# First attention layer: compressed-branch output matmul moved after the other branches and widened to 128 rows; value-product block order, a staging buffer count and a persistent padded score tile

A Trainium2 kernel in Tile, reviewed for correctness before it was run.

## The reference

~~~python
import jax
import jax.numpy as jnp
from jax import lax
import numpy as np
D_MODEL = 1024
BATCH = 1
SEQ = 256
DEPTH = 2
HEAD_DIM = 64
N_HEADS = D_MODEL // HEAD_DIM
MIX_WIDTH = N_HEADS * HEAD_DIM
N_MIXERS = 3
Q_BLOCK = 128
ROPE_THETA = 10000.0
EPS = 1e-6
NEG_INF = -1e30
BIG = 1e30
SCALE = HEAD_DIM ** -0.5
NSA_KV_HEADS = 4
NSA_CMP_LEN = 32
NSA_CMP_STRIDE = 16
NSA_SLC_LEN = 64
NSA_TOPK = 16
NSA_WINDOW = 512
NSA_Q_BLOCK = 64
A_IN = MIX_WIDTH + 6 * NSA_KV_HEADS * HEAD_DIM + 3 * N_HEADS + MIX_WIDTH
SWA_KV_HEADS = 2
SWA_WINDOW = 128
B_IN = MIX_WIDTH + 2 * SWA_KV_HEADS * HEAD_DIM + MIX_WIDTH
C_IN = 3 * MIX_WIDTH + N_HEADS + MIX_WIDTH
kernel_name = 'hybrid_nsa_swasink_fox_trunk'
def layer_counts():
    return tuple(len(range(m, DEPTH, N_MIXERS)) for m in range(N_MIXERS))
def rms_norm(x, gain):
    xf = x.astype(jnp.float32)
    y = xf * lax.rsqrt(jnp.mean(xf * xf, axis=-1, keepdims=True) + EPS)
    return (y * gain.astype(jnp.float32)).astype(x.dtype)
def rope(x, positions):
    half = HEAD_DIM // 2
    inv_freq = ROPE_THETA ** (-jnp.arange(half, dtype=jnp.float32) * 2.0 / HEAD_DIM)
    ang = positions.astype(jnp.float32)[:, :, None, None] * inv_freq
    cos, sin = jnp.cos(ang), jnp.sin(ang)
    xf = x.astype(jnp.float32)
    x1, x2 = xf[..., :half], xf[..., half:]
    return jnp.concatenate([x1 * cos - x2 * sin, x2 * cos + x1 * sin], axis=-1).astype(x.dtype)
def split_heads(t, n):
    b, s, _ = t.shape
    return t.reshape(b, s, n, HEAD_DIM)
def q_groups(q, g):
    b, s, h, d = q.shape
    return q.reshape(b, s, g, h // g, d).transpose(0, 2, 3, 1, 4)
def kv_groups(k):
    return k.transpose(0, 2, 1, 3)
def merge_blocks(o):
    n, b, g, r, qb, d = o.shape
    return o.transpose(1, 0, 4, 2, 3, 5).reshape(b, n * qb, g * r * d)
def masked_softmax(s, mask):
    p = jax.nn.softmax(jnp.where(mask, s, NEG_INF), axis=-1)
    return jnp.where(mask, p, 0.0)
def sink_softmax(s, mask, sink):
    s = jnp.where(mask, s, NEG_INF)
    m = jnp.maximum(jnp.max(s, axis=-1, keepdims=True), sink)
    e = jnp.exp(s - m)
    return e / (jnp.sum(e, axis=-1, keepdims=True) + jnp.exp(sink - m))
def window_attend(qb, k_pad, v_pad, q0, t, window, sink=None):
    span = qb.shape[3] + window
    kb = lax.dynamic_slice_in_dim(k_pad, q0, span, axis=2)
    vb = lax.dynamic_slice_in_dim(v_pad, q0, span, axis=2)
    s_pos = q0 - window + jnp.arange(span)
    diff = t[:, None] - s_pos[None, :]
    mask = (diff >= 0) & (diff < window) & (s_pos[None, :] >= 0)
    s = jnp.einsum('bgrqd,bgkd->bgrqk', qb, kb).astype(jnp.float32) * SCALE
    p = masked_softmax(s, mask) if sink is None else sink_softmax(s, mask, sink)
    return jnp.einsum('bgrqk,bgkd->bgrqd', p.astype(vb.dtype), vb)
def nsa_mixer(h, positions, w_in, q_gain, k_gain, cmp_pos, cmp_w1, cmp_w2, w_out):
    b, s, _ = h.shape
    g = NSA_KV_HEADS
    kvd = g * HEAD_DIM
    sizes = [MIX_WIDTH] + [kvd] * 6 + [3 * N_HEADS]
    q, kc, vc, ks, vs, kw, vw, gl, z = jnp.split(h @ w_in, np.cumsum(sizes).tolist(), axis=-1)
    q = q_groups(rope(rms_norm(split_heads(q, N_HEADS), q_gain), positions), g)
    n_cmp = (s - NSA_CMP_LEN) // NSA_CMP_STRIDE + 1
    cmp_idx = np.arange(n_cmp)[:, None] * NSA_CMP_STRIDE + np.arange(NSA_CMP_LEN)[None, :]
    kc = kv_groups(rope(split_heads(kc, g), positions))
    vc = kv_groups(split_heads(vc, g))
    def compress(t, pos_emb, w1, w2):
        blocks = t[:, :, cmp_idx] + pos_emb
        flat = blocks.reshape(b, g, n_cmp, NSA_CMP_LEN * HEAD_DIM)
        return jax.nn.gelu(flat @ w1) @ w2
    k_cmp = rms_norm(compress(kc, cmp_pos[0], cmp_w1[0], cmp_w2[0]), k_gain[0])
    v_cmp = compress(vc, cmp_pos[1], cmp_w1[1], cmp_w2[1])
    cmp_end = jnp.asarray(cmp_idx[:, -1])
    n_blk = s // NSA_SLC_LEN
    top_n = min(NSA_TOPK, n_blk)
    slc_start = np.arange(n_blk) * NSA_SLC_LEN
    ov = np.minimum(cmp_idx[:, -1][:, None], slc_start[None, :] + NSA_SLC_LEN - 1) - np.maximum(cmp_idx[:, 0][:, None], slc_start[None, :]) + 1
    overlap = jnp.asarray(np.clip(ov, 0, None) / NSA_CMP_LEN, jnp.float32)
    k_slc = kv_groups(rope(rms_norm(split_heads(ks, g), k_gain[1]), positions)).reshape(b, g, n_blk, NSA_SLC_LEN, HEAD_DIM)
    v_slc = kv_groups(split_heads(vs, g)).reshape(b, g, n_blk, NSA_SLC_LEN, HEAD_DIM)
    blk_ids = jnp.arange(n_blk)
    gather = jax.vmap(jax.vmap(lambda blocks, ids: blocks[ids]))
    pad = ((0, 0), (0, 0), (NSA_WINDOW, 0), (0, 0))
    k_win = jnp.pad(kv_groups(rope(rms_norm(split_heads(kw, g), k_gain[2]), positions)), pad)
    v_win = jnp.pad(kv_groups(split_heads(vw, g)), pad)
    def block_fn(i):
        q0 = i * NSA_Q_BLOCK
        t = q0 + jnp.arange(NSA_Q_BLOCK)
        qb = lax.dynamic_slice_in_dim(q, q0, NSA_Q_BLOCK, axis=3)
        sc = jnp.einsum('bgrqd,bgcd->bgrqc', qb, k_cmp).astype(jnp.float32) * SCALE
        pc = masked_softmax(sc, cmp_end[None, :] <= t[:, None])
        o_cmp = jnp.einsum('bgrqc,bgcd->bgrqd', pc.astype(v_cmp.dtype), v_cmp)
        imp = jnp.einsum('bgrqc,cn->bgqn', pc, overlap)
        cur = t // NSA_SLC_LEN
        forced = (blk_ids[None, :] == 0) | (blk_ids[None, :] == cur[:, None]) | (blk_ids[None, :] == cur[:, None] - 1)
        imp = jnp.where(forced, BIG, jnp.where(blk_ids[None, :] > cur[:, None], NEG_INF, imp))
        _, sel = lax.top_k(imp, top_n)
        k_sel = gather(k_slc, sel).reshape(b, g, NSA_Q_BLOCK, top_n * NSA_SLC_LEN, HEAD_DIM)
        v_sel = gather(v_slc, sel).reshape(b, g, NSA_Q_BLOCK, top_n * NSA_SLC_LEN, HEAD_DIM)
        pos_sel = (sel[..., None] * NSA_SLC_LEN + jnp.arange(NSA_SLC_LEN)).reshape(b, g, NSA_Q_BLOCK, top_n * NSA_SLC_LEN)
        ss = jnp.einsum('bgrqd,bgqkd->bgrqk', qb, k_sel).astype(jnp.float32) * SCALE
        ps = masked_softmax(ss, (pos_sel <= t[:, None])[:, :, None])
        o_slc = jnp.einsum('bgrqk,bgqkd->bgrqd', ps.astype(v_sel.dtype), v_sel)
        o_win = window_attend(qb, k_win, v_win, q0, t, NSA_WINDOW)
        return o_cmp, o_slc, o_win
    o_cmp, o_slc, o_win = lax.map(block_fn, jnp.arange(s // NSA_Q_BLOCK))
    gates = jax.nn.sigmoid(gl.astype(jnp.float32)).reshape(b, s, 3, N_HEADS, 1).astype(h.dtype)
    o = (gates[:, :, 0] * merge_blocks(o_cmp).reshape(b, s, N_HEADS, HEAD_DIM)
         + gates[:, :, 1] * merge_blocks(o_slc).reshape(b, s, N_HEADS, HEAD_DIM)
         + gates[:, :, 2] * merge_blocks(o_win).reshape(b, s, N_HEADS, HEAD_DIM))
    return (o.reshape(b, s, MIX_WIDTH) * jax.nn.silu(z)) @ w_out
def swa_sink_mixer(h, positions, w_in, q_gain, k_gain, sinks, w_out):
    b, s, _ = h.shape
    g = SWA_KV_HEADS
    kvd = g * HEAD_DIM
    q, k, v, z = jnp.split(h @ w_in, np.cumsum([MIX_WIDTH, kvd, kvd]).tolist(), axis=-1)
    q = q_groups(rope(rms_norm(split_heads(q, N_HEADS), q_gain), positions), g)
    pad = ((0, 0), (0, 0), (SWA_WINDOW, 0), (0, 0))
    k = jnp.pad(kv_groups(rope(rms_norm(split_heads(k, g), k_gain), positions)), pad)
    v = jnp.pad(kv_groups(split_heads(v, g)), pad)
    sink = sinks.astype(jnp.float32).reshape(1, g, N_HEADS // g, 1, 1)
    def block_fn(i):
        q0 = i * Q_BLOCK
        t = q0 + jnp.arange(Q_BLOCK)
        qb = lax.dynamic_slice_in_dim(q, q0, Q_BLOCK, axis=3)
        return window_attend(qb, k, v, q0, t, SWA_WINDOW, sink)
    o = merge_blocks(lax.map(block_fn, jnp.arange(s // Q_BLOCK)))
    return (o * jax.nn.silu(z)) @ w_out
def fox_mixer(h, w_in, forget_bias, q_gain, k_gain, w_out):
    b, s, _ = h.shape
    q, k, v, fl, z = jnp.split(h @ w_in, np.cumsum([MIX_WIDTH] * 3 + [N_HEADS]).tolist(), axis=-1)
    q = q_groups(rms_norm(split_heads(q, N_HEADS), q_gain), N_HEADS)
    k = kv_groups(rms_norm(split_heads(k, N_HEADS), k_gain))
    v = kv_groups(split_heads(v, N_HEADS))
    log_f = jax.nn.log_sigmoid(fl.astype(jnp.float32) + forget_bias.astype(jnp.float32))
    cum = jnp.cumsum(log_f, axis=1).transpose(0, 2, 1)
    s_pos = jnp.arange(s)
    def block_fn(i):
        q0 = i * Q_BLOCK
        t = q0 + jnp.arange(Q_BLOCK)
        qb = lax.dynamic_slice_in_dim(q, q0, Q_BLOCK, axis=3)
        cq = lax.dynamic_slice_in_dim(cum, q0, Q_BLOCK, axis=2)
        decay = cq[:, :, None, :, None] - cum[:, :, None, None, :]
        sc = jnp.einsum('bgrqd,bgkd->bgrqk', qb, k).astype(jnp.float32) * SCALE + decay
        p = masked_softmax(sc, s_pos[None, :] <= t[:, None])
        return jnp.einsum('bgrqk,bgkd->bgrqd', p.astype(v.dtype), v)
    o = merge_blocks(lax.map(block_fn, jnp.arange(s // Q_BLOCK)))
    return (o * jax.nn.silu(z)) @ w_out
def setup_inputs(seed: int = 0) -> dict:
    key = jax.random.key(seed)
    keys = iter(jax.random.split(key, 32))
    n_a, n_b, n_c = layer_counts()
    def nrm(shape, scale):
        return scale * jax.random.normal(next(keys), shape, jnp.float32)
    def gain(shape):
        return 1.0 + nrm(shape, 0.02)
    cmp_flat = NSA_CMP_LEN * HEAD_DIM
    return {
        'x': nrm((BATCH, SEQ, D_MODEL), 1.0),
        'positions': jnp.broadcast_to(jnp.arange(SEQ, dtype=jnp.int32), (BATCH, SEQ)),
        'norm_gains': gain((DEPTH, D_MODEL)),
        'a_w_in': nrm((n_a, D_MODEL, A_IN), D_MODEL ** -0.5),
        'a_q_gain': gain((n_a, HEAD_DIM)),
        'a_k_gain': gain((n_a, 3, HEAD_DIM)),
        'a_cmp_pos': nrm((n_a, 2, NSA_CMP_LEN, HEAD_DIM), 0.1),
        'a_cmp_w1': nrm((n_a, 2, cmp_flat, HEAD_DIM), cmp_flat ** -0.5),
        'a_cmp_w2': nrm((n_a, 2, HEAD_DIM, HEAD_DIM), HEAD_DIM ** -0.5),
        'a_w_out': nrm((n_a, MIX_WIDTH, D_MODEL), MIX_WIDTH ** -0.5),
        'b_w_in': nrm((n_b, D_MODEL, B_IN), D_MODEL ** -0.5),
        'b_q_gain': gain((n_b, HEAD_DIM)),
        'b_k_gain': gain((n_b, HEAD_DIM)),
        'b_sinks': nrm((n_b, N_HEADS), 0.5),
        'b_w_out': nrm((n_b, MIX_WIDTH, D_MODEL), MIX_WIDTH ** -0.5),
        'c_w_in': nrm((n_c, D_MODEL, C_IN), D_MODEL ** -0.5),
        'c_forget_bias': 4.0 + nrm((n_c, N_HEADS), 0.5),
        'c_q_gain': gain((n_c, HEAD_DIM)),
        'c_k_gain': gain((n_c, HEAD_DIM)),
        'c_w_out': nrm((n_c, MIX_WIDTH, D_MODEL), MIX_WIDTH ** -0.5),
    }
def reference(x, positions, norm_gains, a_w_in, a_q_gain, a_k_gain, a_cmp_pos, a_cmp_w1, a_cmp_w2, a_w_out,
              b_w_in, b_q_gain, b_k_gain, b_sinks, b_w_out,
              c_w_in, c_forget_bias, c_q_gain, c_k_gain, c_w_out):
    for i in range(DEPTH):
        j = i // N_MIXERS
        h = rms_norm(x, norm_gains[i])
        mixer = i % N_MIXERS
        if mixer == 0:
            y = nsa_mixer(h, positions, a_w_in[j], a_q_gain[j], a_k_gain[j], a_cmp_pos[j],
                          a_cmp_w1[j], a_cmp_w2[j], a_w_out[j])
        elif mixer == 1:
            y = swa_sink_mixer(h, positions, b_w_in[j], b_q_gain[j], b_k_gain[j], b_sinks[j], b_w_out[j])
        else:
            y = fox_mixer(h, c_w_in[j], c_forget_bias[j], c_q_gain[j], c_k_gain[j], c_w_out[j])
        x = x + y
    return x
_drawn_inputs = setup_inputs
def setup_inputs(seed=0):
    import zlib
    import numpy as np
    out = dict(_drawn_inputs(seed))
    spreads = {}
    factors = {'norm_gains': 7.527,
     'a_q_gain': 8.0,
     'a_k_gain': 8.0,
     'a_cmp_pos': 4.287,
     'b_q_gain': 8.0,
     'b_k_gain': 8.0,
     'b_sinks': 62.347}
    for name, (base, spread) in spreads.items():
        noise = np.random.default_rng([zlib.crc32(name.encode()), seed]).standard_normal(out[name].shape)
        drawn = base * np.exp(spread * noise) if base else spread * noise
        out[name] = jnp.asarray(drawn.astype(out[name].dtype))
    for name, factor in factors.items():
        out[name] = (out[name] * factor).astype(out[name].dtype)
    return out
~~~

## The kernel before

This version passed the check below.

Parts that the change does not touch are left out, as marked.

~~~python
from contextlib import ExitStack
import numpy as np
import concourse.bass as bass
import concourse.tile as tile
from concourse import mybir
from concourse.masks import make_identity
from concourse._compat import with_exitstack
F32 = mybir.dt.float32
F32R = mybir.dt.float32r
BF = mybir.dt.bfloat16
I32 = mybir.dt.int32
AF = mybir.ActivationFunctionType
ALU = mybir.AluOpType
AX = mybir.AxisListType
PSUM = bass.MemoryType.PSUM
T = 256
D = 1024
HD = 64
NH = 16
EPS = 1e-6
NEG = -1e30
HP, HPZ, HPS, HPT, HPQ, HPF = 200, 200, 0, 100, 0, 0
RSC, QLO = 'p', 'd'
WPS = ('d', 'd', 'd', 'd', 'd', 'd', 'd', 'd', 'd')
PHASES = (4, 13, 23, 29, 37, 43, 49, 55)
PSC0 = 'dp'
PSC1 = 'pp'
PSL = 'pppd'
SQE = 'aaaa'
RSK, KLO = 'p', 'dp'
OZH, QHI, KHI = 'a', 'a', 'a'
KTM = 'pd'
ZE = 'dp'
OZL, RTE, SSE = 'd', 'p', 'd'
NQS, NW1, NWARM, NRAW, NWHL, NP, NPT = 2, 4, 13, 5, 5, 11, 3
TWO_PI_1 = 6.28125
TWO_PI_2 = float((np.float32(2 * np.pi - 6.28125).view(np.int32) & np.int32(-4096)).view(np.float32))
TWO_PI_3 = float(np.float32(2 * np.pi - 6.28125 - TWO_PI_2))
INV_2PI = float(np.float32(1.0 / (2 * np.pi)))
MAGIC = 12582912.0
PI_LOW = 3.1415925
class Pool:
    def __init__(self, eng):
        self.eng = eng
    def tensor_tensor(self, out, a, b, op):
        self.eng.tensor_tensor(out, a, b, op=op)
    def tensor_scalar(self, out, a, s0, s1, op0, op1=None):
        if op1 is None:
            s1, op1 = 1.0, ALU.mult
        self.eng.tensor_scalar(out, a, s0, s1, op0=op0, op1=op1)
    def memset(self, out, value):
        self.eng.memset(out, value)
    def tensor_copy(self, out, a):
        self.eng.tensor_scalar(out, a, 1.0, 1.0, op0=ALU.mult, op1=ALU.mult)
def swap_halves(ap, n):
    p, h, d = ap.ap
    return bass.AP(tensor=ap.tensor, offset=ap.offset + 32, ap=[list(p), list(h), [-32, 2], [1, 32]])
def halves(ap):
    return ap.rearrange("p n (a b) -> p n a b", a=2)
@with_exitstack
def tile_hybrid_trunk(ctx: ExitStack, tc: tile.TileContext, x, positions, norm_gains, a_w_in, a_cmp_pos,
                      a_cmp_w2, a_w_out, b_w_in, b_w_out, small, cmp_w1, out):
    nc = tc.nc
    pool = Pool(nc.gpsimd)
    ENG = {'d': nc.vector, 'p': pool}
    xd = x[0]
    outd = out[0]
    awi, awo, bwi, bwo = a_w_in[0], a_w_out[0], b_w_in[0], b_w_out[0]
    const = ctx.enter_context(tc.tile_pool(name="const", bufs=1))
    wpool = ctx.enter_context(tc.tile_pool(name="wpool", bufs=NWHL))
    work = ctx.enter_context(tc.tile_pool(name="work", bufs=2))
    ps_s = ctx.enter_context(tc.tile_pool(name="ps_s", bufs=2, space=PSUM))
    ps_t = ctx.enter_context(tc.tile_pool(name="ps_t", bufs=2, space=PSUM))
    ps_a = ctx.enter_context(tc.tile_pool(name="ps_a", bufs=1, space=PSUM))
    def bank(name, tag="s"):
        return ps_s.tile([128, 512], F32, name=name, tag=tag)
    def banks(name, tag="acc"):
        return [bank(f"{name}{h}", tag) for h in range(2)]
    def mm(o, l, r, start, stop):
        nc.tensor.matmul(o, lhsT=l, rhs=r, start=start, stop=stop)
    warm = work.tile([128, 256], BF, name="warm", tag="sq", bufs=1)
    nc.gpsimd.memset(warm, 0.0)
    def warm_up(n):
        pw = bank("pw", "acc")
        for i in range(n):
            mm(pw[:, 0:256], warm[:, 0:128], warm, True, True)
    def load_x(name):
        xt = work.tile([128, 2, D], F32, name=name, tag="big", bufs=1)
# ... lines 89 to 93 left out
    WHS = ('aap', 'a', 'aad', 'aad', 'a', 'a', 'a', 'a', 'a')
    PTE = 'a'
# ... lines 96 to 100 left out
    def load_raw(w, k0, nk, c0, n, step=None):
        raw = wpool.tile([128, nk, n], F32, name="wraw", tag="wraw", bufs=NRAW)
# ... lines 103 to 106 left out
    def split_w(raw, step=None):
        wh = wpool.tile(list(raw.shape), F32R, name="wh", tag="wh")
        wl = wpool.tile(list(raw.shape), F32R, name="wl", tag="wl")
        with tc.high_priority(offset=HP if nload[0] >= NLOW else 0):
            hp_ = WHS[sum(nload[0] >= n for n in PHASES)]
            for k in range(0, raw.shape[1], step or raw.shape[1]):
                ks = slice(k, k + (step or raw.shape[1]))
                copy_to(hp_[nload[0] % len(hp_)], wh[:, ks], raw[:, ks])
            pat = WPS[sum(nload[0] >= n for n in PHASES)]
            eng = pat[nload[0] % len(pat)]
            nload[0] += 1
            cut = {'d': raw.shape[1], 'p': 0, 'b': raw.shape[1] // 2}[eng]
# ... lines 119 to 127 left out
    xt0 = work.tile([128, 2, D], F32, name="x", tag="big", bufs=1)
    xh = [xt0[:, h] for h in range(2)]
    grows = work.tile([16, 128], F32, name="grows", tag="rt2")
    posi = const.tile([128, 2], I32, name="posi")
    sm = work.tile([128, 432], F32, name="sm", tag="zt", bufs=1)
    first_w = []
    FK = 1
    def early(c):
# ... lines 136 to 142 left out
        elif c == "m":
            nc.sync.dma_start(sm, bass.AP(tensor=small.tensor, offset=small.offset, ap=[[0, 128], [1, 432]]))
        else:
            n = len(first_w)
            first_w.append(load_raw(awi, 2 * n, 2, 1024, 512, 1 if n < FK else None))
    for c in 'acgwbdmpww':
        early(c)
    warm_up(NWARM)
    ident0 = work.tile([128, 128], F32, name="ident0", tag="rt1")
    make_identity(nc, ident0)
    identr = const.tile([128, 128], F32R, name="identr")
    nc.vector.tensor_copy(identr, ident0)
    ident = identr.bitcast(F32)
    gT = const.tile([128, 16], F32, name="gT")
    pg = ps_t.tile([128, 16], F32, name="pg", tag="pt")
    nc.tensor.transpose(pg, grows, ident[0:16, 0:16])
    nc.vector.tensor_copy(gT, pg)
    mask = const.tile([128, 512], F32, name="mask")
    cmask = const.tile([128, 2, 16], F32, name="cmask")
    valid = const.tile([128, 1], F32, name="valid")
    hmask = const.tile([64, 4], F32, name="hmask")
    def make_masks():
        nc.gpsimd.memset(mask, 0.0)
        nc.gpsimd.memset(cmask, 0.0)
        for c in (128, 384):
            nc.gpsimd.affine_select(out=mask[:, c:c + 128], in_=mask[:, c:c + 128], pattern=[[-1, 128]],
                                    compare_op=ALU.is_ge, fill=NEG, base=0, channel_multiplier=1)
        nc.gpsimd.affine_select(out=mask[:, 0:128], in_=mask[:, 0:128], pattern=[[1, 128]], compare_op=ALU.is_gt, fill=NEG,
                                base=0, channel_multiplier=-1)
        nc.gpsimd.affine_select(out=cmask, in_=cmask, pattern=[[128, 2], [-16, 16]], compare_op=ALU.is_ge, fill=NEG,
                                base=-31, channel_multiplier=1)
        nc.gpsimd.memset(valid, 1.0)
        nc.gpsimd.affine_select(out=valid, in_=valid, pattern=[[0, 1]], compare_op=ALU.is_ge, fill=0.0, base=-31,
                                channel_multiplier=1)
        nc.gpsimd.memset(hmask, 0.5)
        nc.gpsimd.affine_select(out=hmask, in_=hmask, pattern=[[-16, 4]], compare_op=ALU.is_ge, fill=0.0, base=0,
                                channel_multiplier=1)
        nc.gpsimd.affine_select(out=hmask, in_=hmask, pattern=[[16, 4]], compare_op=ALU.is_ge, fill=0.0, base=15,
                                channel_multiplier=-1)
    halfpi = const.tile([128, 1], F32, name="halfpi")
    nc.gpsimd.memset(halfpi, float(np.pi / 2))
    mhalf = const.tile([128, 1], F32, name="mhalf")
    nc.gpsimd.memset(mhalf, -0.5)
    def rsqrt(dst, src, a, b):
        shape = list(src.shape)
        m = work.tile(shape, F32, name="rs_m", tag="rs_m")
        y = work.tile(shape, F32, name="rs_y", tag="rs_y")
        t = work.tile(shape, F32, name="rs_t", tag="rs_t")
# ... lines 191 to 197 left out
    def row_rsqrt(dst, s0, s1, a):
        ss = work.tile(list(dst.shape), F32, name="rs_h", tag="rs_h")
        nc.vector.tensor_tensor(ss, s0, s1, op=ALU.add)
        rsqrt(dst, ss, a, EPS)
    def split(hi, lo, src, first, second):
        copy_to(first, hi, src)
        ENG[second].tensor_tensor(lo, src, hi.bitcast(F32), op=ALU.subtract)
    GE = 'ad'
    def norm_transpose(xt, layer, hT, h, ns=(0, 1)):
        for n in ns:
            pt = ps_t.tile([128, 4, 128], F32, name="ptn", tag="pt")
            for k in range(4):
                nc.tensor.transpose(pt[:, k], xt[:, (4 * n + k) * 128:(4 * n + k + 1) * 128], ident)
            for k in range(4):
                kk = 4 * n + k
                gk = gT[:, 8 * layer + kk:8 * layer + kk + 1]
                hi = hT[:, 0, kk, h * 128:(h + 1) * 128]
                if GE[kk % len(GE)] == 'a':
                    nc.scalar.activation(hi, pt[:, k], AF.Copy, scale=gk)
                else:
                    nc.vector.tensor_scalar(hi, pt[:, k], gk, None, op0=ALU.mult)
                nc.vector.scalar_tensor_tensor(hT[:, 1, kk, h * 128:(h + 1) * 128], pt[:, k], gk, hi.bitcast(F32),
                                               op0=ALU.mult, op1=ALU.subtract)
    def spread(r):
        rows = work.tile([128, T], F32, name="rrows", tag="rrows", bufs=1)
        ones = work.tile([128, 128], F32, name="ones", tag="rt2")
        nc.vector.memset(ones, 1.0)
        pr = ps_t.tile([128, T], F32, name="pr", tag="pt")
        for h in range(2):
            dg = work.tile([128, 128], F32, name="dg", tag="rt1")
            nc.vector.tensor_scalar(dg, ident, r[:, h:h + 1], None, op0=ALU.mult)
            mm(pr[:, h * 128:(h + 1) * 128], ones, dg, True, True)
        nc.scalar.activation(rows, pr, AF.Copy)
        return rows
    def proj(acc, hT, h, w, nk, k0):
        wh, wl = w
        for k in range(nk):
            hh = hT[:, 0, k0 + k, h * 128:(h + 1) * 128]
            hl = hT[:, 1, k0 + k, h * 128:(h + 1) * 128]
            for i, (s, m) in enumerate(((hh, wh), (hh, wl), (hl, wh))):
                mm(acc, s, m[:, k, :], k0 + k == 0 and i == 0, k0 + k == 7 and i == 2)
    def sumsq(dst, ps, n, r):
        sq = work.tile([128, n, HD], F32, name="sq", tag="sq", bufs=1)
        nc.scalar.activation(sq, ps, AF.Square, scale=r)
        ENG[SSE].tensor_reduce(dst, sq, axis=AX.X, op=ALU.add)
    def rope_terms(ps, n, h, tab, eng='d'):
        t1 = work.tile([128, n, HD], F32, name="rt1", tag="rt1")
        t2 = work.tile([128, n, HD], F32, name="rt2", tag="rt2")
# ... lines 246 to 258 left out
    def q_prep(pss, tab, qTs, h0, rf, nrq):
        ssq = work.tile([128, 2, 8], F32, name="qssq", tag="qssq")
# ... lines 261 to 263 left out
        for h in range(2):
            t1, t2 = ts[h]
            ENG[RTE].tensor_tensor(t1, t1, t2, op=ALU.add)
            qs = work.tile([128, 8, 2, HD], F32R, name="qs", tag="qs", bufs=NQS)
            split(qs[:, :, 0, :], qs[:, :, 1, :], t1, QHI, QLO)
            for b in range(2):
                pt = ps_t.tile([128, 4, 128], F32R, name="ptq", tag="pt")
                for i in range(4):
                    nc.tensor.transpose(pt[:, i], qs[:, 4 * b + i].rearrange("p a d -> p (a d)"), identr)
                nc.scalar.activation(qTs[h][:, h0 + 4 * b:h0 + 4 * b + 4, :], pt, AF.Copy)
        root = work.tile([128, 2, 8], F32, name="qr", tag="qr")
        pool.tensor_scalar(ssq, ssq, 1.0, HD * EPS, op0=ALU.mult, op1=ALU.add)
        pool.tensor_tensor(root, ssq, mhalf[:, :, None].to_broadcast([128, 2, 8]), op=ALU.pow)
        pool.tensor_scalar(nrq[:, :, h0:h0 + 8], root, -1.0, 1.0, op0=ALU.mult, op1=ALU.mult)
    def k_prep(pss, ng, tab, kt, c0, rf):
        ssq = work.tile([128, 2, ng], F32, name="kssq", tag="kssq")
        r = work.tile([128, 2, ng], F32, name="kr", tag="kr")
# ... lines 281 to 284 left out
        for h in range(2):
# ... lines 286 to 288 left out
            kp = work.tile([128, 2, ng, 2, HD], F32R, name="kp", tag="qs", bufs=NQS)
            for part in range(2):
# ... lines 291 to 300 left out
                pt = ps_t.tile([128, ng, 128], F32R, name="ptk", tag="pt")
                for g in range(ng):
                    nc.tensor.transpose(pt[:, g], ks[:, g].rearrange("p a d -> p (a d)"), identr)
                nc.scalar.activation(kt[:, part, :, c0[h]:c0[h] + 128], pt, AF.Copy)
    def z_gate(hT, wd, c0, zt, g, rows):
        pz = ps_a.tile([128, 2, T], F32, name="pz", tag="pz")
        for c in range(2):
            w = load_w(wd, 0, 8, c0 + 128 * (2 * g + c), 128)
            for k in range(8):
                sh, sl = w[0][:, k, :], w[1][:, k, :]
                for i, (s, m) in enumerate(((sh, hT[:, 0, k]), (sh, hT[:, 1, k]), (sl, hT[:, 0, k]))):
                    mm(pz[:, c], s, m, c == 0 and k == 0 and i == 0, c == 1 and k == 7 and i == 2)
        th = work.tile([128, 2, T], F32, name="zth", tag="zth", bufs=1)
        with tc.high_priority(offset=HPZ):
            zg = zt[:, 2 * g:2 * g + 2, :]
            nc.vector.tensor_tensor(zg, pz, rows[:, None, :].to_broadcast([128, 2, T]), op=ALU.mult)
            nc.scalar.activation(th, zg, AF.Tanh, scale=0.5)
            if ZE[g % len(ZE)] == 'd':
                nc.vector.scalar_tensor_tensor(zg, th, 1.0, zg, op0=ALU.add, op1=ALU.mult)
            else:
                nc.gpsimd.tensor_scalar(th, th, 1.0, 1.0, op0=ALU.add, op1=ALU.mult)
                nc.gpsimd.tensor_tensor(zg, th, zg, op=ALU.mult)
    def blocks2(ap):
        return ap.rearrange("p (b t) -> p b t", b=2)
    def scores(p, s, mk, nr, floor, nm, total):
        nc.vector.tensor_tensor_reduce(out=p, in0=s, in1=mk, scale=nr, scalar=floor, op0=ALU.add, op1=ALU.min,
                                       accum_out=nm)
        nc.scalar.activation(p, p, AF.Exp, scale=-1.0, bias=nm, accum_out=total)
    def finish_unit(po, zt, h, g4, oz):
        if g4 == 3 and h == 1 and 1:
            zs = zt[:, 6:8, 128:256]
            hi, lo = oz[:, 0, 6:8, :], oz[:, 1, 6:8, :]
            of = work.tile([128, 2, 128], F32, name="of", tag="of")
            nc.vector.scalar_tensor_tensor(hi, po, 0.5, zs, op0=ALU.mult, op1=ALU.mult)
            nc.vector.scalar_tensor_tensor(of, po, 0.5, zs, op0=ALU.mult, op1=ALU.mult)
            nc.vector.tensor_tensor(lo, of, hi.bitcast(F32), op=ALU.subtract)
            return
        of = work.tile([128, 2, 128], F32, name="of", tag="of")
        nc.vector.scalar_tensor_tensor(of, po, 0.5, zt[:, 2 * g4:2 * g4 + 2, h * 128:(h + 1) * 128], op0=ALU.mult,
                                       op1=ALU.mult)
        split(oz[:, 0, 2 * g4:2 * g4 + 2, :], oz[:, 1, 2 * g4:2 * g4 + 2, :], of, OZH, OZL)
    def pv(po, blocks, first):
        for i, (v, ptb) in enumerate(blocks):
            pr = ptb.rearrange("p (a b) t -> p a b t", b=2)
            for par in range(2):
                mm(po[64 * par:64 * par + 64], v, pr[:, :, par, :], first and i == 0, i == len(blocks) - 1)
    def transpose_p(srcs):
        pt = ps_t.tile([128, 4, 128], F32, name="ptp", tag="pt")
        for i, s in enumerate(srcs):
            nc.tensor.transpose(pt[:, i], s, ident)
        sb = work.tile([128, 4, 128], F32, name="ptsb", tag="ptsb", bufs=NPT)
        with tc.high_priority(offset=HPT):
            copy_to(PTE[npt[0] % len(PTE)], sb, pt)
            npt[0] += 1
        return sb
    def out_proj(oz, w, xt, sq_out, last):
        ws = {}
        pys = [banks("pya", "acc"), banks("pyb", "s")]
        acc = [[pys[n][h] for n in range(2)] for h in range(2)]
        KM = 3
        if last:
            tail = ps_a.tile([128, 256], F32, name="tail", tag="pz")
        order = [(kk, n, h) for n in range(2) for kk in range(KM) for h in range(2)]
        order += [(kk, n, h) for h in range(2) for n in range(2) for kk in range(KM, 4)]
        for kk, n, h in order:
            if (kk, n) not in ws:
                ws[kk, n] = load_w(w, 2 * kk, 2, 512 * n, 512)
            wh, wl = ws[kk, n]
            for k in range(2):
                sh, sl = oz[h][:, 0, 2 * kk + k, :], oz[h][:, 1, 2 * kk + k, :]
                if last and h == 1 and n == 1:
                    continue
                for i, (s, m) in enumerate(((sh, wh), (sh, wl), (sl, wh))):
                    mm(acc[h][n], s, m[:, k, :], kk == 0 and k == 0 and i == 0, kk == 3 and k == 1 and i == 2)
            if last and h == 1 and n == 1:
                for q in range(2):
                    for k in range(2):
                        sh, sl = oz[h][:, 0, 2 * kk + k, :], oz[h][:, 1, 2 * kk + k, :]
                        for i, (s, m) in enumerate(((sh, wh), (sh, wl), (sl, wh))):
                            mm(tail if q else acc[h][n][:, 0:256], s, m[:, k, 256 * q:256 * q + 256],
                               kk == 0 and k == 0 and i == 0, kk == 3 and k == 1 and i == 2)
            if kk == 3:
                sl_ = slice(512 * n, 512 * (n + 1))
                if last:
                    for c0, c1, src in (((512, 768, acc[h][n][:, 0:256]), (768, 1024, tail)) if h == 1 and n == 1
                                        else ((512 * n, 512 * n + 512, acc[h][n]),)):
                        nc.vector.tensor_tensor(xt[h][:, c0:c1], src, xt[h][:, c0:c1], op=ALU.add)
                        nc.sync.dma_start(outd[h * 128:(h + 1) * 128, c0:c1], xt[h][:, c0:c1])
                else:
                    nc.vector.tensor_tensor(xt[h][:, sl_], acc[h][n], xt[h][:, sl_], op=ALU.add)
                    sq = work.tile([128, 512], F32, name="xsq", tag="sq", bufs=1)
                    nc.scalar.activation(sq, xt[h][:, sl_], AF.Square, accum_out=sq_out[:, n, h:h + 1])
    hT = work.tile([128, 2, 8, T], F32R, name="hT", tag="hT", bufs=1)
    r0 = const.tile([128, 2], F32, name="r0")
    r0h = const.tile([128, 2], F32, name="r0h")
    r1 = const.tile([128, 2], F32, name="r1")
    nrq0 = const.tile([128, 2, NH], F32, name="nrq0")
    nrq1 = const.tile([128, 2, NH], F32, name="nrq1")
# ... lines 399 to 402 left out
    def row_factors():
        sq = work.tile([128, 2, D], F32, name="x2", tag="oz")
        s2 = work.tile([128, 4], F32, name="ss2", tag="sqs")
# ... lines 406 to 416 left out
    sinks = const.tile([128, NH], F32, name="sinks")
    kgain0 = const.tile([64, HD], F32, name="kgain0")
    posf = const.tile([128, 2], F32, name="posf")
    trig0 = const.tile([128, 2, 3, 32], F32, name="trig0")
    tabc = const.tile([128, 2, 6, HD], F32, name="tabc")
    tabs = const.tile([128, 2, 6, HD], F32, name="tabs")
    nsink = const.tile([128, NH], F32, name="nsink")
    def rope_tables(cp):
        trig = cp.tile([128, 2, 3, 32], F32, name="trig")
# ... lines 426 to 429 left out
        ang = work.tile([128, 2, 32], F32, name="ang", tag="rt1")
        for h in range(2):
            eng.tensor_scalar(ang[:, h], inv_freq, posf[:, h:h + 1], None, op0=ALU.mult)
        kf = work.tile([128, 2, 32], F32, name="kf", tag="rt2")
        tm = work.tile([128, 2, 32], F32, name="tm", tag="rt1")
# ... lines 435 to 437 left out
            eng.tensor_scalar(tm, kf, -c, None, op0=ALU.mult)
            eng.tensor_tensor(ang, tm, ang, op=ALU.add)
        eng.tensor_scalar(ang, ang, PI_LOW, -PI_LOW, op0=ALU.min, op1=ALU.max)
        aba = work.tile([128, 2, 32], F32, name="aba", tag="rt2")
        nc.scalar.activation(trig[:, :, 1, :], ang, AF.Sin)
        nc.vector.scalar_tensor_tensor(aba, ang, -1.0, ang, op0=ALU.mult, op1=ALU.max)
        nc.scalar.activation(trig[:, :, 2, :], aba, AF.Sin, bias=halfpi, scale=-1.0)
        eng.tensor_scalar(trig[:, :, 0, :], trig[:, :, 1, :], -1.0, None, op0=ALU.mult)
        for h in range(2):
            nc.vector.tensor_scalar(trig0[:, h], trig[:, h], r0[:, h:h + 1], None, op0=ALU.mult)
        for lo, hi, tr in ((0, 4, trig0), (4, 6, trig)):
            for h in range(2):
                nc.gpsimd.tensor_tensor(halves(tabc[:, h, lo:hi]), halves(gains[:, lo:hi]),
                                        tr[:, h, 2, None, None, :].to_broadcast([128, hi - lo, 2, 32]), op=ALU.mult)
                nc.gpsimd.tensor_tensor(halves(tabs[:, h, lo:hi]), swap_halves(gains[:, lo:hi], hi - lo),
                                        tr[:, h, None, 0:2, :].to_broadcast([128, hi - lo, 2, 32]), op=ALU.mult)
        pool.tensor_copy(sinks, sm[:, 416:432])
        pool.tensor_scalar(nsink, sm[:, 416:432], -1.0, None, op0=ALU.mult)
        pool.tensor_copy(kgain0, sm[0:64, 64:128])
    kt = work.tile([128, 2, 4, 528], F32R, name="kt", tag="big", bufs=1)
    vv = const.tile([128, 2, 2, 4, HD], F32, name="vv", tag="vv")
    gate = const.tile([128, 2, 3, NH], F32, name="gate")
    vbd = const.tile([64, 4, 4, HD], F32, name="vbd", tag="vbd")
    K_SLC, K_WIN = (144, 0), (272, 400)
    qTs = [work.tile([128, NH, 128], F32R, name=f"qT{h}", tag="qT") for h in range(2)]
    def queries(n):
        acc = banks("aq")
        for kk in range(4):
            w = load_w(awi, 2 * kk, 2, 512 * n, 512)
            for h in range(2):
                proj(acc[h], hT, h, w, 2, 2 * kk)
        q_prep([heads(acc[h]) for h in range(2)], 0, qTs, 8 * n, r0, nrq0)
    with tc.tile_pool(name="cmp", bufs=1) as cp:
        w2 = cp.tile([128, HD], F32, name="w2")
        posr = cp.tile([16, 2, 128], F32, name="posr", tag="hr")
        ktv = [cp.tile([128, 5, 272], F32, name=f"ktv{i}") for i in range(2)]
        for i in range(2):
            ENG[KTM[i]].memset(ktv[i], 0.0)
        acc = banks("akc")
        for kk in range(4):
            w = split_w(first_w[kk], 1 if kk < FK else None) if kk < len(first_w) else load_w(awi, 6, 2, 1024, 512)
            for h in range(2):
                proj(acc[h], hT, h, w, 2, 2 * kk)
        for c in 'mrt':
            {'r': row_factors, 't': lambda: rope_tables(cp), 'm': make_masks, 's': lambda: rows0.append(spread(r0))}[c]()
        nc.sync.dma_start(w2, a_cmp_w2[0].rearrange("i e d -> (i e) d"))
        nc.sync.dma_start(posr, a_cmp_pos[0].rearrange("i (j a) d -> j i (a d)", a=2))
        for i in range(2):
            pp = ps_t.tile([128, 16], F32, name="pp", tag="pt")
            nc.tensor.transpose(pp, posr[:, i], ident[0:16, 0:16])
            nc.vector.tensor_copy(ktv[i][:, 4, 0:32:2], pp)
        for h in range(2):
            kd = cp.tile([128, 2, 4, 2, HD], F32, name="kd", tag="kd", bufs=1)
# ... lines 491 to 496 left out
            for i in range(2):
                pt = ps_t.tile([128, 4, 128], F32, name="ptc", tag="pt")
                for g in range(4):
                    nc.tensor.transpose(pt[:, g], kd[:, i, g].rearrange("p a d -> p (a d)"), ident)
                nc.scalar.activation(ktv[i][0:64, 0:4, 128 * h:128 * h + 128], pt[0:64], AF.Copy)
                s = 1 - h
                nc.scalar.activation(ktv[i][64:128, 0:4, 128 * h + s - 1:128 * h + 127], pt[64:128, :, s:128],
                                     AF.Copy)
        w1 = []
        def load_w1():
            w1.append(work.tile([128, 2, 16, HD], F32, name="w1", tag="zt", bufs=1))
# ... lines 508 to 518 left out
        def keys_window():
# ... lines 520 to 530 left out
            for h in range(2):
                nc.scalar.activation(vv[:, 1, h], accv[h][:, 0:256].rearrange("p (g d) -> p g d", d=HD), AF.Copy,
                                     scale=r0[:, h:h + 1])
                gt = work.tile([128, 48], F32, name="gt", tag="gt", bufs=1)
# ... lines 535 to 537 left out
        def compress():
            ph = bank("ph")[:, 0:80].rearrange("p (g c) -> p g c", c=16)
            for j in range(16):
                for i in range(2):
                    mm(ph[64 * i:64 * i + 64], w1[0][:, i, j, :], ktv[i][:, :, 2 * j:2 * j + 241:16], j == 0, j == 15)
            hb = cp.tile([128, 1], F32, name="hb")
            nc.vector.tensor_copy(hb, ph[:, 4, 0:1])
            hx = cp.tile([128, 4, 16], F32, name="hx")
            nc.vector.tensor_scalar(hx, ph[:, 0:4, :], hb, None, op0=ALU.add)
            hs = cp.tile([128, 4, 16], F32, name="hs")
# ... lines 548 to 552 left out
            pk = bank("pk")[0:64, 0:HD]
            mm(pk, hx[0:64].rearrange("p g c -> p (g c)"), w2[0:64], True, True)
            kcm = cp.tile([64, HD], F32, name="kcm")
            kcs = cp.tile([64, HD], F32, name="kcs")
            ssq = cp.tile([64, 1], F32, name="cssq")
            r = cp.tile([64, 1], F32, name="cr")
            nc.scalar.activation(kcm, pk, AF.Copy, scale=0.5)
            nc.scalar.activation(kcs, kcm, AF.Square, accum_out=ssq)
            rsqrt(r, ssq, 1.0 / HD, EPS)
            nc.vector.scalar_tensor_tensor(kcm, kcm, r, kgain0, op0=ALU.mult, op1=ALU.mult)
            kp = cp.tile([64, 2, 2, HD], F32R, name="kp", tag="hr")
            kdup = kcm[:, None, :].to_broadcast([64, 2, HD])
            nc.vector.tensor_copy(kp[:, 0], kdup)
            nc.vector.tensor_tensor(kp[:, 1], kdup, kp[:, 0].bitcast(F32), op=ALU.subtract)
            pt = ps_t.tile([128, 2, 64], F32R, name="ptkc", tag="pt")
            for part in range(2):
                nc.tensor.transpose(pt[:, part], kp[:, part].rearrange("p a d -> p (a d)"), identr[0:64, 0:64])
            for part in range(2):
                nc.vector.tensor_copy(kt[:, part, :, 128:144], pt[:, part].rearrange("p (g c) -> p g c", c=16))
            hr = cp.tile([128, 4, 4, 16], F32, name="hr", tag="kd")
            nc.vector.tensor_copy(hr[64:128], hx[64:128, :, None, :].to_broadcast([64, 4, 4, 16]))
            pvc = bank("pvc")[0:64, 0:256].rearrange("p (g d) -> p g d", d=HD)
            for g in range(4):
                mm(pvc[:, g], hr[64:128, g].rearrange("p a b -> p (a b)"), w2[64:128], True, True)
            for a in range(4):
                nc.vector.tensor_scalar(vbd[:, :, a, :], pvc, hmask[:, a:a + 1], None, op0=ALU.mult)
        if not rows0:
            rows0.append(spread(r0))
        load_w1()
        for step in 'wsn':
            {'s': keys_selected, 'w': keys_window, 'n': compress, 'q': lambda: queries(0)}[step]()
    att = ctx.enter_context(tc.tile_pool(name="att", bufs=2))
    zt = work.tile([128, 8, T], F32, name="zt", tag="zt", bufs=1)
    ozs = [work.tile([128, 2, 8, 128], F32R, name=f"oz{h}", tag="oz") for h in range(2)]
    def zs0(g):
        z_gate(hT, awi, 2608, zt, g, rows0[0])
    def attend0(g):
        for h in range(2):
            qT, oz = qTs[h], ozs[h]
            nb = h + 1
            nm = att.tile([128, 4, 2], F32, name="nm", tag="nm", bufs=4)
            sums = att.tile([128, 4, 3], F32, name="sums", tag="sums", bufs=4)
            cs = att.tile([128, 4, 16], F32, name="cs", tag="cs")
            ps = []
            for i in range(4):
                hd = 4 * g + i
                nr = nrq0[:, h, hd:hd + 1]
                p = att.tile([128, 2, nb, 128], F32, name="p", tag="p", bufs=NP)
                ps.append(p)
                if h == 0:
                    s = bank("s0")
                    for part in range(2):
                        mm(s[:, 0:272], qT[:, hd, :], kt[:, part, g, 128:400], part == 0, part == 1)
                    nc.vector.scalar_tensor_tensor(cs[:, i, :], s[:, 0:16], nr, cmask[:, 0], op0=ALU.mult,
                                                   op1=ALU.subtract)
                    svs = [s[:, 16:144], s[:, 144:272]]
                    mks = [mask[:, 128:256]] * 2
                else:
                    svs, mks = [], [blocks2(mask[:, 128:384]), blocks2(mask[:, 256:512])]
                    for m in range(2):
                        s = bank(f"s{m + 1}")
                        w = (272, 256)[m]
                        for part in range(2):
                            mm(s[:, 0:w], qT[:, hd, :], kt[:, part, g, 272 * m:272 * m + w], part == 0, part == 1)
                        svs.append(s[:, 0:288].rearrange("p (b t) -> p b t", b=2)[:, :, 0:128] if m == 0
                                   else blocks2(s[:, 0:256]))
                        if m == 0:
                            nc.vector.scalar_tensor_tensor(cs[:, i, :], s[:, 128:144], nr, cmask[:, 1], op0=ALU.mult,
                                                           op1=ALU.subtract)
                for m in range(2):
                    pm = p[:, m, 0] if h == 0 else p[:, m]
                    scores(pm, svs[m], mks[m], nr, 3e38, nm[:, i, m:m + 1], sums[:, i, m + 1:m + 2])
            cm = att.tile([128, 4], F32, name="cm", tag="cm")
            nc.vector.tensor_reduce(cm, cs, axis=AX.X, op=ALU.min)
            nc.vector.tensor_tensor(cs, cs, cm[:, :, None].to_broadcast([128, 4, 16]), op=ALU.subtract)
            nc.scalar.activation(cs, cs, AF.Exp, scale=-1.0)
            nc.vector.tensor_reduce(sums[:, :, 0], cs, axis=AX.X, op=ALU.add)
            rg = att.tile([128, 4, 3], F32, name="rg", tag="rg")
            nc.vector.reciprocal(rg, sums)
            nc.vector.tensor_tensor(rg, rg, gate[:, h, :, 4 * g:4 * g + 4].rearrange("p m i -> p i m"), op=ALU.mult)
            nc.vector.tensor_tensor(cs, cs, rg[:, :, 0:1].to_broadcast([128, 4, 16]), op=ALU.mult)
            for i in range(4):
                for m in range(2):
                    pm = ps[i][:, m].rearrange("p b t -> p (b t)")
                    ENG[(PSC0, PSC1)[h][m]].tensor_scalar(pm, pm, rg[:, i, m + 1:m + 2], None, op0=ALU.mult)
            ptc = ps_t.tile([64, 128], F32, name="ptcs", tag="pt")
            nc.tensor.transpose(ptc, cs.rearrange("p a b -> p (a b)"), ident)
            pcs = att.tile([64, 128], F32, name="pcs", tag="pcs")
            nc.vector.tensor_copy(pcs, ptc)
            po = ps_a.tile([128, 2, 128], F32, name="po", tag="pa")
            for pr in range(2):
                mm(po[:, pr], vbd[:, g, :, :].rearrange("p a d -> p (a d)")[:, 128 * pr:128 * pr + 128], pcs,
                   pr == 0, False)
            blocks = []
            for m in range(2):
                for b in range(nb):
                    kb = (b, 1 - b)[m == 0] if h == 1 else 0
                    blocks.append((vv[:, m, kb, g, :], transpose_p([ps[i][:, m, b] for i in range(4)])))
            pv(po, blocks, False)
            finish_unit(po, zt, h, g, oz)
    for step in 'q0 z0 q1 a0 z1 a1 z2 a2 z3 a3'.split():
        {'q': queries, 'z': zs0, 'a': attend0}[step[0]](int(step[1:]))
    sqs = work.tile([128, 2, 2], F32, name="sqs1", tag="sqs")
    xh = load_x("x1")
    out_proj(ozs, awo, xh, sqs, False)
    hT = work.tile([128, 2, 8, T], F32R, name="hT1", tag="hT", bufs=1)
    with tc.high_priority(offset=200):
        for h in range(2):
            norm_transpose(xh[h], 1, hT, h)
    row_rsqrt(r1, sqs[:, 0], sqs[:, 1], 1.0 / D)
    for h in range(2):
        for tb in (tabc, tabs):
            pool.tensor_scalar(tb[:, h, 4:6], tb[:, h, 4:6], r1[:, h:h + 1], None, op0=ALU.mult)
    rows1 = spread(r1)
    kt1 = const.tile([128, 2, 2, T], F32R, name="kt1", tag="vbd")
    v1 = const.tile([128, 2, 2, HD], F32, name="v1", tag="vv")
    qTs = [work.tile([128, NH, 128], F32R, name=f"qTb{h}", tag="qT") for h in range(2)]
    def queries1(n):
        acc = banks("aqb")
        order = [(kk, h) for h in range(2) for kk in range(4)] if n == 0 else [(kk, h) for kk in range(4) for h in range(2)]
        ws = {}
        for kk, h in order:
# ... lines 675 to 687 left out
    zt = work.tile([128, 8, T], F32, name="zt1", tag="zt", bufs=1)
    ozs = [work.tile([128, 2, 8, 128], F32R, name=f"ozb{h}", tag="oz") for h in range(2)]
    def zs1(u):
        z_gate(hT, bwi, 1280, zt, u, rows1)
    def attend1(u):
        for h in range(2):
# ... lines 694 to 696 left out
            nm = att.tile([128, 4], F32, name="nm1", tag="nm", bufs=4)
            sums = att.tile([128, 4], F32, name="sums1", tag="sums", bufs=4)
            es = att.tile([128, 4], F32, name="es", tag="es")
            ps = []
            per = 4 // nb
            for a in range(nb):
                s = bank("sb")
                sv = s.rearrange("p (c k) -> p c k", k=128 * nb)
                for i in range(per):
                    j = per * a + i
                    for part in range(2):
                        mm(sv[:, i], qT[:, 4 * u + j, :], kt1[:, part, g, 0:128 * nb], i == 0 and part == 0,
                           i == per - 1 and part == 1)
                for i in range(per):
                    j = per * a + i
                    p = att.tile([128, nb, 128], F32, name="pb", tag="p", bufs=NP)
# ... lines 713 to 717 left out
            rg = att.tile([128, 4], F32, name="rg1", tag="rg")
# ... lines 719 to 723 left out
            po = ps_a.tile([128, 2, 128], F32, name="po1", tag="pa")
            pv(po, [(v1[:, b, g, :], transpose_p([ps[i][:, b] for i in range(4)])) for b in range(nb)], True)
            finish_unit(po, zt, h, u, oz)
    for step in 'q0 k0 z0 a0 q1 z1 a1 z2 a2 z3 a3'.split():
        {'q': queries1, 'k': lambda n: keys1(), 'z': zs1, 'a': attend1}[step[0]](int(step[1:]))
    out_proj(ozs, bwo, xh, None, True)
_INS = ['x', 'positions', 'norm_gains', 'a_w_in', 'a_cmp_pos', 'a_cmp_w2', 'a_w_out', 'b_w_in', 'b_w_out']
def kernel(**inputs):
# ... lines 732 to 742 left out
    laid = {'small': small, 'cmp_w1': cmp_w1}
    nc = _bacc.Bacc("TRN2", target_bir_lowering=False, num_devices=1)
    arrays, args = {}, []
    for name in _INS + list(laid):
        a = _np.ascontiguousarray(laid[name] if name in laid else inputs[name])
        arrays[f"in_{name}_dram"] = a
        args.append(nc.dram_tensor(f"in_{name}_dram", a.shape, _mybir.dt.from_np(a.dtype), kind="ExternalInput").ap())
    out = nc.dram_tensor("out_0_dram", (1, T, D), F32, kind="ExternalOutput").ap()
# ... lines 751 to 755 left out
~~~

## The change

The first layer's value products now open the output accumulation with the selected and window blocks, taken in reverse, and the compressed branch joins last. Its copy into `pcs` therefore no longer feeds the group's first matmul. The compressed operands are padded to 128 rows: `vbd` gets a zeroed upper half, and two persistent `cwide` tiles carry zero columns, so the transpose and the matmul use the full array. `NPT` rises to 4 so that all four transposed probability blocks of a unit can be live when the reversed loop starts.

~~~diff
--- before.py
+++ after.py
@@ -31,9 +31,9 @@
 OZH, QHI, KHI = 'a', 'a', 'a'
 KTM = 'pd'
 ZE = 'dp'
 OZL, RTE, SSE = 'd', 'p', 'd'
-NQS, NW1, NWARM, NRAW, NWHL, NP, NPT = 2, 4, 13, 5, 5, 11, 3
+NQS, NW1, NWARM, NRAW, NWHL, NP, NPT = 2, 4, 13, 5, 5, 11, 4
 TWO_PI_1 = 6.28125
 TWO_PI_2 = float((np.float32(2 * np.pi - 6.28125).view(np.int32) & np.int32(-4096)).view(np.float32))
 TWO_PI_3 = float(np.float32(2 * np.pi - 6.28125 - TWO_PI_2))
 INV_2PI = float(np.float32(1.0 / (2 * np.pi)))
@@ -338,13 +338,13 @@
         of = work.tile([128, 2, 128], F32, name="of", tag="of")
         nc.vector.scalar_tensor_tensor(of, po, 0.5, zt[:, 2 * g4:2 * g4 + 2, h * 128:(h + 1) * 128], op0=ALU.mult,
                                        op1=ALU.mult)
         split(oz[:, 0, 2 * g4:2 * g4 + 2, :], oz[:, 1, 2 * g4:2 * g4 + 2, :], of, OZH, OZL)
-    def pv(po, blocks, first):
-        for i, (v, ptb) in enumerate(blocks):
+    def pv(po, blocks, last):
+        for i, (v, ptb) in enumerate(reversed(blocks)):
             pr = ptb.rearrange("p (a b) t -> p a b t", b=2)
             for par in range(2):
-                mm(po[64 * par:64 * par + 64], v, pr[:, :, par, :], first and i == 0, i == len(blocks) - 1)
+                mm(po[64 * par:64 * par + 64], v, pr[:, :, par, :], i == 0, last and i == len(blocks) - 1)
     def transpose_p(srcs):
         pt = ps_t.tile([128, 4, 128], F32, name="ptp", tag="pt")
         for i, s in enumerate(srcs):
             nc.tensor.transpose(pt[:, i], s, ident)
@@ -456,9 +456,13 @@
         pool.tensor_copy(kgain0, sm[0:64, 64:128])
     kt = work.tile([128, 2, 4, 528], F32R, name="kt", tag="big", bufs=1)
     vv = const.tile([128, 2, 2, 4, HD], F32, name="vv", tag="vv")
     gate = const.tile([128, 2, 3, NH], F32, name="gate")
-    vbd = const.tile([64, 4, 4, HD], F32, name="vbd", tag="vbd")
+    vbd = const.tile([128, 4, 4, HD], F32, name="vbd", tag="vbd")
+    nc.gpsimd.memset(vbd[64:128], 0.0)
+    cwide = [const.tile([128, 8, 16], F32, name=f"cwide{i}") for i in range(2)]
+    for i in range(2):
+        nc.gpsimd.memset(cwide[i], 0.0)
     K_SLC, K_WIN = (144, 0), (272, 400)
     qTs = [work.tile([128, NH, 128], F32R, name=f"qT{h}", tag="qT") for h in range(2)]
     def queries(n):
         acc = banks("aq")
@@ -574,9 +578,9 @@
             pvc = bank("pvc")[0:64, 0:256].rearrange("p (g d) -> p g d", d=HD)
             for g in range(4):
                 mm(pvc[:, g], hr[64:128, g].rearrange("p a b -> p (a b)"), w2[64:128], True, True)
             for a in range(4):
-                nc.vector.tensor_scalar(vbd[:, :, a, :], pvc, hmask[:, a:a + 1], None, op0=ALU.mult)
+                nc.vector.tensor_scalar(vbd[0:64, :, a, :], pvc, hmask[:, a:a + 1], None, op0=ALU.mult)
         if not rows0:
             rows0.append(spread(r0))
         load_w1()
         for step in 'wsn':
@@ -591,9 +595,10 @@
             qT, oz = qTs[h], ozs[h]
             nb = h + 1
             nm = att.tile([128, 4, 2], F32, name="nm", tag="nm", bufs=4)
             sums = att.tile([128, 4, 3], F32, name="sums", tag="sums", bufs=4)
-            cs = att.tile([128, 4, 16], F32, name="cs", tag="cs")
+            cw = cwide[h]
+            cs = cw[:, 0:4]
             ps = []
             for i in range(4):
                 hd = 4 * g + i
                 nr = nrq0[:, h, hd:hd + 1]
@@ -634,22 +639,22 @@
             for i in range(4):
                 for m in range(2):
                     pm = ps[i][:, m].rearrange("p b t -> p (b t)")
                     ENG[(PSC0, PSC1)[h][m]].tensor_scalar(pm, pm, rg[:, i, m + 1:m + 2], None, op0=ALU.mult)
-            ptc = ps_t.tile([64, 128], F32, name="ptcs", tag="pt")
-            nc.tensor.transpose(ptc, cs.rearrange("p a b -> p (a b)"), ident)
-            pcs = att.tile([64, 128], F32, name="pcs", tag="pcs")
+            ptc = ps_t.tile([128, 128], F32, name="ptcs", tag="pt")
+            nc.tensor.transpose(ptc, cw.rearrange("p a b -> p (a b)"), ident)
+            pcs = att.tile([128, 128], F32, name="pcs", tag="pcs")
             nc.vector.tensor_copy(pcs, ptc)
             po = ps_a.tile([128, 2, 128], F32, name="po", tag="pa")
-            for pr in range(2):
-                mm(po[:, pr], vbd[:, g, :, :].rearrange("p a d -> p (a d)")[:, 128 * pr:128 * pr + 128], pcs,
-                   pr == 0, False)
             blocks = []
             for m in range(2):
                 for b in range(nb):
                     kb = (b, 1 - b)[m == 0] if h == 1 else 0
                     blocks.append((vv[:, m, kb, g, :], transpose_p([ps[i][:, m, b] for i in range(4)])))
             pv(po, blocks, False)
+            for pr in range(2):
+                mm(po[:, pr], vbd[:, g, :, :].rearrange("p a d -> p (a d)")[:, 128 * pr:128 * pr + 128], pcs,
+                   False, pr == 1)
             finish_unit(po, zt, h, g, oz)
     for step in 'q0 z0 q1 a0 z1 a1 z2 a2 z3 a3'.split():
         {'q': queries, 'z': zs0, 'a': attend0}[step[0]](int(step[1:]))
     sqs = work.tile([128, 2, 2], F32, name="sqs1", tag="sqs")
~~~

## The check

The check is the build for the chip, then a run in the instruction-level simulator with its race detector on. The run must end, and the outputs must be finite and agree with the reference within bounds. The ways it can end:

A. it passes
B. a data race: two accesses to the same memory (SBUF, PSUM or DRAM) that nothing orders, a PSUM bank conflict among them
C. a semaphore race: a wait that different increments can meet, or an increment or clear that is not ordered with a wait and can change what the wait sees
D. deadlock or hang: instructions wait on each other for ever, whether the build finds the cycle, the simulator stops, or the run times out
E. NaN or inf turns up in an output or on the way
F. wrong values: finite, but they differ from the reference by more than the check allows
G. a read of memory that was never written or still holds another tile's data, or an access out of bounds
H. the build refuses the kernel: no space, an operand or instruction that the hardware rules do not allow, or a check of the builder such as low-precision accumulation
I. the chip stops the program with an error

## The review, before the run

**PSUM group on `po`.** `pv` now opens with `i == 0`. The two `par` matmuls of that trip write partitions 0–63 and 64–127, each over all 256 columns. On the Trainium skill's PSUM page, a starting matmul clears written-bits only in the quadrants it writes, so `par` 1 cannot clear `par` 0. `attend1` already ran this shape with two blocks.

The compressed matmuls follow with start `False`. Every bit in their columns is set by then, so they add. The only stop is at `pr == 1`. `z_gate` uses the same form, with its stop on the second column half only. `finish_unit` reads `po` after the last write, and Tile orders that.

**`pv` callers.** `attend1` passes `True`, which formerly meant first and now means last. Start is unconditional on trip 0 and stop falls on the final trip, so its flags are unchanged. `attend0` passes `False` and closes the group itself. Each block travels with its `v` in one tuple, so reversing keeps the pairs together.

**`ptsb` slots.** With h = 1 there are 2 × 2 = 4 blocks. The reversed loop reads the fourth first, and the first block is released only by the last `pv` trip. Three slots would form a cycle, but `NPT` is 4, so all four copies land. A following unit's copies wait for this unit's `pv`, which needs nothing later. The h = 0 units and `attend1` need at most two. No cycle was found through `pt` (2), `pa` (1), `pcs` (2) or `p` (11).

**`cwide`.** There is one tile per h, written again for each g. The next `cs[:, i, :]` write must follow the previous unit's transpose. Tile tracks that because both touch the same tile. The cost is overlap only. With no `tag`, the two names must give two slots; `ktv{i}` already relies on this in a one-buffer pool.

**Initialisation.** `cwide[i]` is zeroed in full and `cs` covers columns 0–63, so the 128×128 transpose reads only written data. `vbd[64:128]` is zeroed and `vbd[0:64, :, a, :]` is filled for every a. Rows 64–127 contribute 0 × 0.

**Shapes.** `ptc`, `pcs` and the `vbd` slice are all 128×128. `ptc` fits one bank. `vbd` stays 4096 B per partition, so `kt1` under the same tag is unaffected. `kt1`'s first write waits for the last `vbd` matmul.

**Numerics.** Only the fp32 summation order changes. All four selection blocks are always chosen, so rounding cannot flip a selection.

**SBUF space deserves the least trust.** Per partition, from the visible tiles with 32-byte padding:
- `const` is about 19168 B before the change.
- `wpool` is 15 × 4096 = 61440 B. The `PHASES` counts fit loads of at most 4096 B.
- `work` is about 104832 B, with `ptsb` at three slots.
- `att` is about 24704 B and exceeds `cmp`, which is closed before `att` opens.

The total before is about 210144 B. The change adds 2048 (`ptsb`) + 1024 (`cwide`) − 512 (old `cs`) = 2560 B, giving about 212704 B. The skill's SBUF page puts the usable space near 208 KiB, which is 212992 B. That leaves under 300 B. `gains` and `inv_freq` appear to be views of `sm`, which agrees with its 432 columns, so they add nothing. One omitted tile of a few hundred bytes would overflow, but none is implied by the visible code.

**Races and semaphores.** All synchronisation is Tile's. The memsets and the later Vector writes touch tracked tiles.

Chances: A 0.72, B 0.01, C 0.01, D 0.04, E 0.01, F 0.03, G 0.01, H 0.16, I 0.01

Forecast: A

## The result

The version passed the check.

## An earlier try

An earlier version of this change deadlocked:

~~~text
DeadlockException: Deadlock detected!
Tile x1_2170 (needed by I-2171, InstDMACopy from kernel.py::90) is waiting for a slot of tag 'big' of pool 'work' (bufs=1); all of that tag's slots are held by kt_191.
Tile ptsb_1362 (needed by I-1363, InstActivation from kernel.py::98) is waiting for a slot of tag 'ptsb' (without tag= or offset=, a tile's tag is its name) of pool 'work' (bufs=3); all of that tag's slots are held by ptsb_1341, ptsb_1348, ptsb_1355.
Tile ptp_1511 (needed by I-1512, InstMatmult from kernel.py::350) is waiting for a slot of tag 'pt' of pool 'ps_t' (bufs=2); all of that tag's slots are held by ptp_1357, ptp_1504.
Tile wh_2269 (needed by I-2271, InstActivation from kernel.py::98) is waiting for a slot of tag 'wh' (without tag= or offset=, a tile's tag is its name) of pool 'wpool' (bufs=5); all of that tag's slots are held by wh_2179, wh_2197, wh_2215, wh_2233, wh_2251.
Tile p_1736 (needed by I-1741, InstCustomDveAnt from kernel.py::326) is waiting for a slot of tag 'p' (without tag= or offset=, a tile's tag is its name) of pool 'att' (bufs=11); all of that tag's slots are held by p_1446, p_1455, p_1464, p_1473, p_1530, p_1542, p_1554, p_1566, p_1709, p_1718, p_1727.
[cut]
~~~

From that version to this one:

~~~diff
--- before.py
+++ after.py
@@ -26,19 +26,19 @@
 PSC0 = 'dp'
 PSC1 = 'pp'
 PSL = 'pppd'
 SQE = 'aaaa'
 RSK, KLO = 'p', 'dp'
 OZH, QHI, KHI = 'a', 'a', 'a'
 KTM = 'pd'
 ZE = 'dp'
 OZL, RTE, SSE = 'd', 'p', 'd'
-NQS, NW1, NWARM, NRAW, NWHL, NP, NPT = 2, 4, 13, 5, 5, 11, 3
+NQS, NW1, NWARM, NRAW, NWHL, NP, NPT = 2, 4, 13, 5, 5, 11, 4
 TWO_PI_1 = 6.28125
 TWO_PI_2 = float((np.float32(2 * np.pi - 6.28125).view(np.int32) & np.int32(-4096)).view(np.float32))
 TWO_PI_3 = float(np.float32(2 * np.pi - 6.28125 - TWO_PI_2))
 INV_2PI = float(np.float32(1.0 / (2 * np.pi)))
 MAGIC = 12582912.0
 PI_LOW = 3.1415925
 class Pool:
     def __init__(self, eng):
         self.eng = eng
~~~

## Which parts matter

Each of these was run through the same check:

- the change without its part at lines 35 to 35 (from `NQS, NW1, NWARM, NRAW, NWHL, NP, NPT = 2, 4, 13, 5, 5, 11, 3`) of the kernel before: deadlocked ("DeadlockException: Deadlock detected! / Tile x1_2170 (needed by I-2171, InstDMACopy from kernel.py::90) is waiting for a slot of tag 'big' of pool 'work' (bufs=1); all of that tag's slots are held by kt_191. / Tile ptsb_1362 (needed by I-1363, InstActivation from kernel.py::98) is waiting for a slot of tag 'ptsb' (without tag= or offset=, a tile's tag is its name) of pool 'work' (bufs=3); all of that tag's slots are held by ptsb_1341, ptsb_1348, ptsb_1355.")

## Why

**Slot count of `ptsb`.** This is the one part that the runs isolate. `pv` now walks `enumerate(reversed(blocks))`, so its first trip reads the block that was transposed last. An h = 1 unit of `attend0` has 2 × 2 = 4 blocks, because `nb = h + 1`. All four `ptsb` tiles must therefore be live before the first value matmul can start.

With `NPT` at 3 the build stopped with `Deadlock detected!`. The held tiles `ptsb_1341`, `ptsb_1348`, `ptsb_1355` and the waiting `ptsb_1362` are 7 numbers apart. That is one `transpose_p` call: a PSUM tile, four transposes, a staging tile and a copy. They are four consecutive blocks. An h = 0 unit has only two blocks, so these belong to one h = 1 unit.

In code order the three holders come first and the waiter fourth. The holders are released by later `pv` trips. Those trips accumulate into the same `po` behind the first trip, and the first trip needs the waiter. The cycle closes inside one tag.

The other printed lines can be read as following from this.
- `ptp_1357` comes before `ptp_1511` and keeps its slot, because its copy is the one that needs `ptsb_1362`.
- `ptp_1504` also comes before `ptp_1511`. Its staging copy is later in the `ptsb` tag's order.
- `kt_191` comes before `x1_2170` and is held while attention still has scores to compute.

The `p` and `wh` queues fit the same stall. The list is cut, so the whole chain is not shown.

With four slots, every copy of the unit lands and its `pv` needs no further `ptsb` slot. The next unit's copies then wait for this unit's `pv`, which can run. An h = 0 unit and the second layer's units use at most two blocks. The kernel before used three slots with forward order and passed, since its first trip freed the first block.

**Start and stop flags on `po`.** `pv` passes `i == 0` as start, and the two `par` matmuls of that trip cover partitions 0–63 and 64–127. A starting matmul clears written-bits over the bank in the quadrants it writes, as the Trainium skill's page "PSUM — Partial Sum Buffer" states. Neither half can therefore clear the other.

The compressed matmuls then use `False, pr == 1` and add. Had they kept `pr == 0` as start while moved to the end, the first would have cleared the bits of all four quadrants. Both would then have overwritten the value products. Had `pv` kept `first and i == 0` with `False` passed, nothing would have opened the group. Neither slip was run.

**The renamed argument.** `attend1` is not edited and still passes `True`. It now means last, and start on the first trip no longer depends on it, so its flags are the same as before.

**Padded operands.** `nc.gpsimd.memset(vbd[64:128], 0.0)` and the memset of each `cwide[i]` fill the rows and columns that the wider transpose and matmul read. Without them, the wider transpose and matmul would read unwritten memory. The simulator fills such memory with NaN. This was not run.

**Two `cwide` tiles.** `name=f"cwide{i}"` gives two tags, and so two slots in the one-buffer `const` pool. The tool message confirms that a tile's tag is its name when no other is given. One shared name would have left only one slot for two tiles that are live together (not run). Reuse over g is ordered because the next write of `cs` and the previous transpose touch the same tile.

**What is not settled.** Only the `NPT` part was left out in a run. The order change, the padding and the persistent tiles were not tested apart. The build accepted the SBUF total, but no run prints the margin left. No timing is shown.

## On a chip

The simulator follows the PSUM written-bits, but nothing printed shows this kernel on a chip, so the late-joining accumulation there rests on the skill's PSUM page, which measured clearing per bank and quadrant on trn2. Whether the new order or the wider matmul saves time rests on nothing shown.

## The review in hindsight

The forecast was right. The step that decided it was "Three slots would form a cycle, but `NPT` is 4, so all four copies land", which counted the blocks of an h = 1 unit and saw that the reversed loop reads the fourth first. The run without the `NPT` edit confirms that count: three held `ptsb` tiles and a fourth waiting.

The flag check and the `cwide` naming check also held. The naming claim leaned on `ktv{i}`, and the tool message now states the rule directly.

The review gave its least trust, and 0.16 on H, to SBUF space. It worked that out with numbers from the visible tiles and found that the total fits. The build agreed that it fits, though its actual total is not printed. No real flaw shows in the reasoning.

## What to carry to other kernels

When a consumer loop is reversed over staged tiles, count how many must be live before its first trip, taking the largest unit. A slot count that sufficed for forward order can close a cycle, as three slots for four blocks did here. When a matmul moves from the head of an accumulation group to its end, check that start is now set on the matmuls that come first in each bank and quadrant and no longer on the moved one, that stop is set on the last, and check every caller of a helper whose flag argument has changed meaning.
